# A change to a kernel

A Trainium2 kernel in raw Bass. Each change is traced through the code before it is run; then its result is given, and at the end why.

## The inputs

From the reference program:

~~~python
D_MODEL = 1024
BATCH = 1
SEQ = 512
DEPTH = 2
N_MIXERS = 3
HEAD_DIM = 64
DIFF_HEADS = D_MODEL // (2 * HEAD_DIM)
ATTN_QBLOCK = 128
DIL_HEADS = D_MODEL // HEAD_DIM
DIL_PATTERNS = ((128, 1), (512, 4), (2048, 16))
DIL_QBLOCK = 64
RWKV_HEADS = D_MODEL // HEAD_DIM
DECAY_LORA = 64
AAA_LORA = 64
GATE_LORA = 128
MEM_LEN = 256
XATT_HEADS = 4
D_FF = 2816
CONV_WIDTH = 3
ALPHA = (2 * DEPTH) ** 0.25
BETA = (8 * DEPTH) ** -0.25
LN_EPS = 1e-5
GN_EPS = 64e-5
NEG_INF = -1e30
N_A = len(range(0, DEPTH, N_MIXERS))
N_B = len(range(1, DEPTH, N_MIXERS))
N_C = len(range(2, DEPTH, N_MIXERS))
DEPTH_2 = 1
CHUNK = 64
GLA_HEADS = 4
GLA_DK = 64
GLA_DV = 128
GLA_GATE_RANK = 16
GLA_TAU = 16.0
ATT_HEADS = 8
ATT_DH = 64
IDX_HEADS = 8
IDX_DH = 32
TOPK_MAX = 256
Q_BLOCK = CHUNK
REL_BUCKETS = 32
REL_MAX_DIST = 128
N_GROUPS = 4
EXPERTS_PER_GROUP = 8
N_EXPERTS = N_GROUPS * EXPERTS_PER_GROUP
EXPERT_TOPK = 2
D_EXPERT = 128
EPS = 1e-6
GLA_QK_W = GLA_HEADS * GLA_DK
def setup_inputs(seed=0):
    out = dict(first_inputs(seed))
    for name, value in second_inputs(seed + 1).items():
        if name != "x":
            out[name + "_2"] = value
    return out
def setup_inputs(seed=0):
    import zlib
    import numpy as np
    out = dict(_drawn_inputs(seed))
    spreads = {}
    factors = {'diff_lambda': 5.7,
     'diff_subln': 3.174,
     'ffn_conv_b': 3.189,
     'g_gla_2': 10.674,
     'g_q_2': 8.0,
     'g_k_2': 8.0,
     'b_rg_2': 26.809,
     'b_re_2': 17.576,
     'rel_bias_2': 4.168,
     'g_ffn_2': 2.86}
    for name, (base, spread) in spreads.items():
        noise = np.random.default_rng([zlib.crc32(name.encode()), seed]).standard_normal(out[name].shape)
        drawn = base * np.exp(spread * noise) if base else spread * noise
        out[name] = jnp.asarray(drawn.astype(out[name].dtype))
    for name, factor in factors.items():
        out[name] = (out[name] * factor).astype(out[name].dtype)
    return out
~~~

## The kernel

This version passes the check below. Parts that the changes do not touch are left out, as marked.

~~~python
import math
from contextlib import ExitStack
import numpy as np
import concourse.bass as bass
from concourse import mybir
F32 = mybir.dt.float32
F32R = mybir.dt.float32r
I32 = mybir.dt.int32
ALU = mybir.AluOpType
ACT = mybir.ActivationFunctionType
AX_X = mybir.AxisListType.X
P = 128
T = 512
TT = T // P
D = 1024
KC = D // P
# ... lines 17 to 19 left out
UC = 256
# ... lines 21 to 28 left out
EXPERTS, GROUPS, PER_GROUP = 32, 4, 8
TILES = 7
# ... lines 31 to 55 left out
    def at(self):
        return slice(self.base, self.base + 1) if self.reg is None or self.step == 0 else bass.ds(self.v, 1)
def tables():
    f = np.float32
    eye = np.eye(P, dtype=f)
    half = np.zeros((P, P), f)
# ... lines 62 to 65 left out
    idx = np.tile(np.arange(PER_GROUP, dtype=f), 16)
    const = np.concatenate([eye, half, np.full((P, P), 1 / D, f), np.full((P, P), 1 / P, f), later, rep,
# ... lines 68 to 89 left out
    spare_rows = np.zeros((P, TILES, PER_GROUP + 1), f)
    spare_rows[:, :, PER_GROUP] = T + t[:, None] + P * np.arange(TILES)[None, :]
    return {"one_row": np.ones((1, T), f), "zeros": np.zeros((P, D), f), "spare_rows": spare_rows, "const": const, "route": route, "diff_bias": diff_bias.astype(f), "dil_bias": dil_bias,
            "inv_slope": inv_slope, "onehot": onehot}
def program(nc, a, out):
    with ExitStack() as ctx:
        base = (nc.sbuf_base + 31) // 32 * 32
        def at(name, kb, shape, dt=F32):
            return nc.alloc_sbuf_tensor_at(name, shape, dt, offset=base + int(kb * 1024))
        def sem(name):
            return ctx.enter_context(nc.semaphore(name))
# ... lines 101 to 103 left out
        raw = at("raw", 48, [P, 2, KC, UC])
        wh = at("wh", 64, [P, 2, KC, UC], F32R)
# ... lines 106 to 119 left out
        A0 = 146
# ... lines 121 to 145 left out
        x_v = at("x_v", A0 + 32, [P, 2, D])
# ... lines 147 to 169 left out
        e_tok = at("e_tok", A0 + 16, [P, TT, D])
# ... lines 171 to 174 left out
        m_tmp = at("m_tmp", A0 + 49, [P, TT, GROUPS, PER_GROUP])
        m_e = at("m_e", A0 + 49.5, [P, 5, TT, PER_GROUP])
        m_g = at("m_g", A0 + 50.25, [P, 16, TT])
        m_oh = at("m_oh", A0 + 50.5, [P, 3, TT, GROUPS])
        p_w = at("p_w", A0 + 50.75, [P, 192])
        p_row = at("p_row", A0 + 51.5, [P, TT], I32)
        p_group = at("p_group", A0 + 51.75, [P, 3], I32)
        e_cw = at("e_cw", A0 + 52, [P, TILES, PER_GROUP + 1])
        m_cw = at("m_cw", A0 + 52.5, [P, TT, PER_GROUP + 1])
        p_token = at("p_token", A0 + 52.75, [P, TILES], I32)
        e_sg = at("e_sg", A0 + 53, [P, 2, 2, P])
        e_hid = at("e_hid", A0 + 55, [P, 2, 2, P])
        e_rows = at("e_rows", A0, [P, 2, D])
        e_xh = at("e_xh", 16, [P, 2, KC, P], F32R)
        e_xl = at("e_xl", 24, [P, 2, KC, P], F32R)
        e_hh = at("e_hh", 32, [P, 2, PER_GROUP, P], F32R)
# ... lines 191 to 198 stand in the diff
        s_e3 = at("s_e3", A0 + 4, [P, 2, T])
        s_pt = at("s_pt", A0, [P, 2, T])
        s_z02 = at("s_z02", A0 + 54, [P, 2, T])
        gate_a = at("gate_a", A0 + 38, [P, KC, T])
        gate_b = at("gate_b", A0 + 14, [P, KC, T])
        gh = at("gh", 114, [P, TT, T], F32R)
        gl = at("gl", 122, [P, TT, T], F32R)
        sh = at("sh", 130, [P, TT, T], F32R)
        sl = at("sl", 138, [P, TT, T], F32R)
        s_z13 = (at("s_z13a", 136, [P, T]), at("s_z13b", 144, [P, T]))
        g_st = at("g_st", 130, [P, 2, 8, P])
        i_r = at("i_r", 142, [P, 2, T])
        ps = ctx.enter_context(nc.psum_tensor("ps", [P, 8, T], F32))
        flat = ps[:, :, :].rearrange("p b n -> p (b n)")
        sorted_x = nc.dram_tensor("sorted_x", [TILES * P, D], F32).ap()
        sorted_cw = nc.dram_tensor("sorted_cw", [TILES * P, PER_GROUP + 1], F32).ap()
        sorted_r = nc.dram_tensor("sorted_r", [TILES * P, D], F32).ap()
# ... lines 216 to 238 left out
        UNITS = 191
        raw_in = [sem("raw_in0"), sem("raw_in1")]
        hi_done, lo_done = sem("hi_done"), sem("lo_done")
        chunk_done = sem("chunk_done")
        drained = [sem("drained0"), sem("drained1")]
        rows_landed = [sem(f"rows_landed{n}") for n in range(4)]
        tables_in, p_in, m_in, lam_in, zs_out = (sem(n) for n in ("tables_in", "p_in", "m_in", "lam_in", "zs_out"))
        zc_out, mean_mm, keep_mm = sem("zc_out"), sem("mean_mm"), sem("keep_mm")
        z_line = sem("z_line")
        lam_step = sem("lam_step")
        xh_ready, xl_ready = sem("xh_ready"), sem("xl_ready")
        scaled, sq_done, acc_s_done, acc_q_done = sem("scaled"), sem("sq_done"), sem("acc_s_done"), sem("acc_q_done")
        stat_mm, ln_act, ln_dve = sem("stat_mm"), sem("ln_act"), sem("ln_dve")
        cent, nrm, z_ready = sem("cent"), sem("nrm"), sem("z_ready")
        d_qk, d_scored, d_negm, d_exp, d_rec, d_mix = (sem("d_" + n) for n in ("qk", "scored", "negm", "exp", "rec", "mix"))
        d_half, d_tr, d_ptr, d_pv, d_osb, d_st, d_ln, d_on, d_z = (
            sem("d_" + n) for n in ("half", "tr", "ptr", "pv", "osb", "st", "ln", "on", "z"))
        ah_ready, al_ready = sem("ah_ready"), sem("al_ready")
        lbias_in = sem("lbias_in")
        l_qk, l_scored, l_negm, l_exp, l_rec, l_mix, l_tr, l_ptr, l_pv, l_ah, l_al = (
            sem("l_" + n) for n in ("qk", "scored", "negm", "exp", "rec", "mix", "tr", "ptr", "pv", "ah", "al"))
        mh_done, ml_done = sem("mh_done"), sem("ml_done")
        x_qk, x_max, x_negm, x_exp, x_rec, x_mix, x_tr, x_ptr, x_pv, x_ah, x_al = (
            sem("x_" + n) for n in ("qk", "max", "negm", "exp", "rec", "mix", "tr", "ptr", "pv", "ah", "al"))
        sm_done, wi_tr, wi_s, i_qk, i_relu, i_acc, i_cut, i_mask, i_edge = (
            sem(n) for n in ("sm_done", "wi_tr", "wi_s", "i_qk", "i_relu", "i_acc", "i_cut",
                             "i_mask", "i_edge"))
        wa_in, g_mm, g_abs, g_la, g_ex, g_kd, g_state, g_o, g_sq, g_st_mm, g_ln, g_n, g_y, \
            g_hh, g_ll = (sem(n) for n in ("wa_in", "g_mm", "g_abs", "g_la", "g_ex", "g_kd",
                                           "g_state", "g_o", "g_sq", "g_st_mm", "g_ln", "g_n", "g_y", "g_hh",
                                           "g_ll"))
        q_sq, q_mm, q_ln, q_n = (sem("q_" + n) for n in ("sq", "mm", "ln", "n"))
        lines_in = [sem("lines_in0"), sem("lines_in1")]
        gated = sem("gated")
        s_bm, s_qk, s_scored, s_negm, s_exp, s_rec, s_mix, s_tr, s_ptr, s_pv, s_hh, s_ll = (
            sem("s_" + n) for n in ("bm", "qk", "scored", "negm", "exp", "rec", "mix", "tr", "ptr", "pv", "hh", "ll"))
# ... lines 275 to 281 stand in the diff
        r_in = [sem("r_in0"), sem("r_in1")]
        o_out = [sem("o_out0"), sem("o_out1")]
        f_cd, f_left, f_gd, f_hh, f_hl = (sem("f_" + n) for n in ("c", "left", "g", "hh", "hl"))
        NORM_AT = [(n + 1, 3 * n + 3) for n in range(6)] + [(6, 20), (8, 22)]
        MEAN, SQUARE, VAR, RSTD = 4, 5, 6, 7
        MIXED = 7
        def dil_units(pg, j):
            first = 6 + 9 * (pg // 2) + 4 * (pg % 2) + j
            if pg < DIL_H // 2 - 1 and j < 3:
                return [(Lin(U_ATT[1] + first), pg + 1, j, None)]
            if pg >= DIL_H // 2 - 2:
                return []
            group = pg // 2 + 1
            if pg % 2 == 0:
                return [(Lin(U_ATT[1] + first), None, 0, group)]
            return [(Lin(U_ATT[1] + first + k), None, k + 1, group) for k in range(2)]
# ... lines 298 to 309 left out
        def s_e(n, hd):
            return s_e012[:, n % 4, hd] if n % 4 < 3 else s_e3[:, hd]
        def s_z(p, hd):
            return s_z13[hd][:] if p % 2 else s_z02[:, hd]
        def i_m(i, a, b):
            row = P * (i * (i + 1) // 2)
            return i_mask_of[:, row + a:row + b]
        HIDDEN, DOWN = 0, 1
        PAIRS = PER_GROUP // 2
        EXPERT_PAIRS = TILES * PAIRS
        EXPERT_UNITS = []
        for g in range(EXPERT_PAIRS + 2):
            if g < EXPERT_PAIRS:
                EXPERT_UNITS += [(HIDDEN, g, half) for half in range(2)]
# ... lines 324 to 329 stand in the diff
                return [(tile + 1, q - 1)]
            return []
        def hidden_bank(g):
            return ps[:, (0, 1, 7)[g % 3]]
        def gates_and_ups(g):
            return hidden_bank(g).rearrange("p (e s n) -> p s e n", e=2, s=2)
        def turned_after(v):
            turned = []
            for back in (1, 2):
                if v >= back:
                    kind, g, half = EXPERT_UNITS[v - back]
                    if kind == HIDDEN and half == 1 and (back == 1) == (g == EXPERT_PAIRS - 1):
                        turned.append(g)
            return turned
# ... lines 344 to 350 left out
        def emptied(eng, u):
            eng.wait_ge(drained[slot_of(u)], (u.half() * 2 + 2).v)
        def over(eng, u0, n, body, peel=2):
# ... lines 354 to 357 left out
            if pairs > 1:
                with eng.Fori(0, pairs) as i:
# ... lines 360 to 368 left out
        def _(sp):
            def load(u, *parts):
# ... lines 371 to 373 left out
                for dst, src in parts:
                    sp.dma_start(dst(s), src).then_inc(raw_in[s], 16)
            def square(u, w, col, k0=0, kcs=KC):
# ... lines 377 to 379 left out
                load(u, (lambda s: raw[:, s, 0:h, :], w3[:, k0:k0 + h, cols]),
                     (lambda s: raw[:, s, h:kcs, :], w3[:, k0 + h:k0 + kcs, cols]))
            def pair(u, w, c0, c1):
                w3 = w.rearrange("(k p) n -> p k n", p=P)
                load(u, (lambda s: raw[:, s, :, 0:P], w3[:, :, bass.ds(c0, P)]),
                     (lambda s: raw[:, s, :, P:UC], w3[:, :, bass.ds(c1, P)]))
# ... lines 386 to 389 left out
            square(Lin(1), qkv, D)
# ... lines 391 to 396 left out
            def diff_unit(u):
                square(Lin(u), qkv, u // 3 * UC + u % 3 * D)
# ... lines 399 to 401 left out
            def after_attention(layer, w_o):
# ... lines 403 to 405 left out
                sp.dma_start(memory_in[:], a["mem"]).then_inc(m_in, 16)
# ... lines 407 to 425 left out
            def dil_load(u, pg, p, group):
                if group is None:
                    pair(u, lqkv, 3 * p * D + pg * P, (3 * p + 1) * D + pg * P)
                else:
                    square(u, lqkv, (3 * p + 2) * D + group * UC)
            sp.wait_ge(x_ptr, TT)
            sp.dma_start(l_bias[:], a["dil_bias"]).then_inc(lbias_in, 16)
            sp.dma_start(inv_slope, a["inv_slope"]).then_inc(lbias_in, 16)
# ... lines 434 to 442 left out
            load(Lin(U_SM), (lambda s: raw[:, s, :, 0:40], w3[:, :, C_KI:C_KI + 40]),
                 (lambda s: raw[:, s, :, 64:80], w3[:, :, C_AL:C_AL + 16]))
# ... lines 445 to 459 left out
            for n, (u, col) in enumerate(((U_QB, C_QB), (U_KB, C_KB), (U_VB, C_VB))):
# ... lines 461 to 476 left out
            line_bias(2)
            square(Lin(U_GB), w_in, C_GB)
            line_bias(3)
            for k in range(1, 4):
                square(Lin(U_GB + k), w_in, C_GB + k * UC)
            br_g = a["w_br_gla_2"][0].rearrange("(k p) n -> p k n", p=P)
            br_s = a["w_br_att_2"][0].rearrange("(k p) n -> p k n", p=P)
            over(sp, U_BR, KC, lambda u, k: load(
                u, (lambda s: raw[:, s, 0:4, 0:P], br_g[:, :, bass.ds((k * P).v, P)]),
                (lambda s: raw[:, s, 4:8, 0:P], br_s[:, :, bass.ds((k * P).v, P)])))
            over(sp, U_OUT, 4, lambda u, k: square(u, a["w_out_2"][0], (k * UC).v))
            w_gate = a["w_gate_2"][0].rearrange("e (p k) n -> p e k n", k=KC)
            w_up = a["w_up_2"][0].rearrange("e (p k) n -> p e k n", k=KC)
# ... lines 490 to 503 stand in the diff
                if tile >= 2:
                    sp.wait_ge(e_xtr, 2 * (tile - 1))
                sp.dma_start(e_rows[:, tile % 2, :], sorted_x[tile * P:(tile + 1) * P, :]
                             ).then_inc(lines_in[tile % 2], 16)
            def residual_rows(tile):
                if tile >= 2:
                    sp.wait_ge(y_sb, tile - 1)
                sp.dma_start(e_res[:, tile % 2, :], sorted_r[tile * P:(tile + 1) * P, :]).then_inc(r_in[tile % 2], 16)
            sp.wait_ge(chunk_done, 2 * U_OUT)
            sp.wait_ge(b_sum, KC)
            expert_weights(0, 0)
            expert_weights(1, 0)
            sp.dma_start(m_rb[:, 0:EXPERTS], a["b_re_2"].to_broadcast([P, EXPERTS])).then_inc(route_in, 16)
            sp.dma_start(m_rb[:, EXPERTS:36], a["b_rg_2"].to_broadcast([P, GROUPS])).then_inc(route_in, 16)
            load(Lin(U_RT),
                 (lambda s: raw[:, s, :, 0:EXPERTS], a["w_re_2"][0].rearrange("(k p) n -> p k n", p=P)),
                 (lambda s: raw[:, s, :, EXPERTS:36], a["w_rg_2"][0].rearrange("(k p) n -> p k n", p=P)))
            sp.wait_ge(lo_done, U_RT)
            expert_weights(2, 0)
            sp.wait_ge(z_ready, KC * 8)
# ... lines 524 to 532 stand in the diff
            over_group = [sp.value_load(p_group[0:1, n:n + 1], min_val=0, max_val=GROUPS - 1)
# ... lines 534 to 543 stand in the diff
                    expert_weights(v, tile if tile < GROUPS else over_group[tile - GROUPS])
        @block.gpsimd
# ... lines 546 to 554 stand in the diff
                assert (last - first) % 2 == 0 and first % 2 == 0
                with pool.Fori(0, (last - first) // 2) as i:
                    low(Lin(first, 2, i), n)
                    low(Lin(first + 1, 2, i), n)
            lows(0, U_GA + 2)
            for n in range(SHARED_STEPS):
                p, i = n // TT, n % TT
                w, z0 = P * (i + 1), ZC - P * i
                if i == 0:
                    pool.wait_ge(lines_in[p % 2], 32 * (p // 2) + 32)
                if n == 0:
                    pool.wait_ge(i_mask, TT)
                    pool.wait_ge(g_ll, TT)
                for hd in range(2):
# ... lines 569 to 576 left out
            lows(U_OUT, UNITS - 1)
            low(Lin(UNITS - 1))
# ... lines 579 to 587 left out
            for t in range(TT):
                pool.wait_ge(x_row, t + 1)
                pool.indirect_dma_start(sorted_r, bass.IndirectOffsetOnAxis(ap=p_row[:, t:t + 1], axis=0),
                                        x_tok[t][:], None).then_inc(r_sent, 16)
            pool.wait_ge(p_step, 21)
            for tile in range(TILES):
                pool.wait_ge(y_sb, tile + 1)
                pool.indirect_dma_start(out, bass.IndirectOffsetOnAxis(ap=p_token[:, tile:tile + 1], axis=0),
                                        e_y[:, tile % 2, :], None).then_inc(o_out[tile % 2], 16)
            for b in range(2):
                pool.wait_ge(o_out[b], 16 * ((TILES + 1 - b) // 2))
        @block.scalar
        def _(act):
            def high(u, n=UC):
                s = slot_of(u)
                if u.step == 0 and u.base >= UNITS:
                    return
# ... lines 605 to 611 stand in the diff
                act.wait_ge(chunk_done, (u * 2 + (j + 1)).v)
            def copy_half(u, j, dst, func=ACT.Copy, scale=1.0):
                done(u, j)
                act.activation(dst(j), bank(j), func, scale=scale).then_inc(drained[slot_of(u)], 1)
            def copy_out(u, dst, func=ACT.Copy, scale=1.0):
                copy_half(u, 0, dst, func, scale)
                high(u + 2)
                copy_half(u, 1, dst, func, scale)
            def exp_and_ln():
                act.preload_act_table_set("natural_log_exp_and_others")
            exp_and_ln()
            for c in range(KC):
                act.wait_ge(rows_landed[c // 2], 16)
                act.activation(xh[:, c], X[:, c], ACT.Copy).then_inc(xh_ready, 1)
# ... lines 626 to 631 left out
            act.activation(subln8, par[:, 0, R_SUBLN:R_SUBLN + 1], ACT.Copy, scale=1 - LAMBDA_INIT)
            def bias_line():
                act.wait_ge(z_line, 2)
                for j in range(2):
                    act.activation(zline[:, j * T:(j + 1) * T], ps[0:8, 5 + j], ACT.Copy).then_inc(z_line, 1)
# ... lines 637 to 650 left out
            def diff_copy(n):
# ... lines 652 to 655 left out
                act.activation(d_pt[:, h % 2, :, i * P:(i + 1) * P],
                               ps[:, 6 + n % 2].rearrange("p (k q) -> p k q", k=TT), ACT.Copy).then_inc(d_ptr, 1)
            def diff_head(h, stage):
                if stage == 0:
# ... lines 660 to 662 left out
                    act.activation(d_o[:], ps[:, 2], ACT.Copy).then_inc(d_osb, 1)
# ... lines 664 to 671 left out
                else:
                    act.wait_ge(d_on, h + 1)
                    act.activation(ps[:, 3], t2[:, 0], ACT.Copy, scale=subln8).then_inc(d_z, 1)
                    act.wait_ge(d_z, h + 1)
                    act.activation(ah[:, h], ps[:, 3], ACT.Copy).then_inc(ah_ready, 1)
            def diff_step(n):
# ... lines 678 to 689 left out
                for stage, after in enumerate((6, 7, 9)):
# ... lines 691 to 705 left out
            def dil_project(u, pg, p, group):
                if group is None:
# ... lines 708 to 720 left out
            def dil_copy(n, turn):
# ... lines 722 to 724 left out
                act.activation(l_pt[:, n % 2, turn], ps[:, flip_bank(n, turn)], ACT.Copy).then_inc(l_ptr, 1)
            def dil_high(pg):
                act.wait_ge(l_pv, TT * pg + TT)
                act.activation(ah[:, pg], ps[:, 2], ACT.Copy).then_inc(l_ah, 1)
            def dil_step(n, units):
# ... lines 730 to 743 left out
                for k, (u, pg, p, group) in enumerate(units):
                    if k == 0 and group is None:
# ... lines 746 to 750 left out
                    if group is None:
# ... lines 752 to 754 left out
            def norm(n, g_row, b_row=None, keep=False, memory=None):
# ... lines 756 to 771 left out
                for c in range(KC):
# ... lines 773 to 778 left out
                    if b_row is None:
                        act.activation(z, t2[:, c % 2], ACT.Copy, scale=par[:, 0, g_row + c:g_row + c + 1]
# ... lines 781 to 790 left out
                    else:
                        act.activation(xh[:, c], z, ACT.Copy).then_inc(xh_ready, 1)
# ... lines 793 to 818 left out
            def memory(layer):
                for b in range(4):
                    act.wait_ge(m_in, 16 * layer + 16)
                    act.activation(mh[:, 2 * b:2 * b + 2, :], memory_in[:, 2 * b:2 * b + 2, :], ACT.Copy
                                   ).then_inc(mh_done, 1)
            def after_attention(layer):
# ... lines 825 to 840 left out
                def memory_unit(k):
                    u = Lin(u0 + k)
                    if k < 4:
                        done(u, 0)
                        act.activation(x_k[:, 2 * k], bank(0)[:, 0:M], ACT.Copy).then_inc(drained[slot_of(u)], 1)
                    done(u, 1)
                    high(u + 2)
                    if k < 4:
                        act.activation(x_k[:, 2 * k + 1], bank(1)[:, 0:M], ACT.Copy).then_inc(drained[slot_of(u)], 1)
# ... lines 850 to 852 left out
                def queries(u, k):
                    for j in range(2):
# ... lines 855 to 857 left out
                        act.activation(x_q[:, (k * 2 + j).at(), :], ps[:, j:j + 1],
                                       ACT.Copy).then_inc(drained[slot_of(u)], 1)
                over(act, U_MQ[layer], 4, queries)
                for i in range(TT + 2):
# ... lines 862 to 871 left out
                    if i >= 2:
# ... lines 873 to 875 left out
                        act.activation(x_pt[:, :, (i - 2) * P:(i - 1) * P],
                                       flat[:, s:s + 1024].rearrange("p (k q) -> p k q", k=8), ACT.Copy
                                       ).then_inc(x_ptr, 1)
                for c in range(KC):
                    act.wait_ge(x_pv, KC * layer + c + 1)
                    act.activation(ah[:, c], ps[:, 4 + c % 4], ACT.Copy).then_inc(x_ah, 1)
# ... lines 882 to 884 left out
                for part, width in enumerate(HIDDEN_PARTS):
                    def hidden(u, k):
# ... lines 887 to 896 left out
                        act.activation(ah[:, k.at(), :], f_y[:, b:b + 1], ACT.Copy).then_inc(f_hh, 1)
# ... lines 898 to 907 left out
            act.wait_ge(lbias_in, 32)
            for unit in dil_first():
                dil_project(*unit)
            for n, (pg, j) in enumerate(DIL_STEPS):
# ... lines 912 to 918 left out
            def unit(u, dst, func=ACT.Copy, scale=1.0):
# ... lines 920 to 925 left out
            act.activation(sm_t[0:80, :], ps[0:80, 0, :], ACT.Copy).then_inc(sm_done, 1)
            done(Lin(U_SM), 1)
            high(Lin(U_SM + 2))
            act.activation(i_k[:], ps[:, 1], ACT.Copy).then_inc(drained[s], 1)
            act.sem_inc(drained[s], 1)
            act.wait_ge(wi_tr, 1)
            act.activation(wi_row, ps[:, 4, 0:32].rearrange("p (t n) -> p t n", t=TT), ACT.Copy, scale=1 / 16
# ... lines 933 to 942 left out
            for k in range(2):
                u = Lin(U_VA + k)
                for j in range(2):
# ... lines 946 to 948 left out
                    act.activation(g_v[:, 2 * j:2 * j + 2, k * UC:(k + 1) * UC],
                                   bank(j).rearrange("p (t n) -> p t n", t=2), ACT.Copy
# ... lines 951 to 972 left out
            def gla_squares(h):
# ... lines 974 to 976 left out
                act.activation(zz[:, h % 2], ps[:, 4 + h], ACT.Copy).then_inc(g_sq, 1)
# ... lines 978 to 987 left out
            def gla_high(h):
                act.wait_ge(g_y, h + 1)
                act.activation(gh[:, h], zz[:, h % 2], ACT.Copy).then_inc(g_hh, 1)
# ... lines 991 to 1002 left out
            def shared_values(k, j):
                u = Lin(U_VB + k)
                done(u, j)
                act.activation(s_v[:, 2 * j:2 * j + 2, k * UC:(k + 1) * UC],
                               bank(2 * k + j).rearrange("p (t n) -> p t n", t=2), ACT.Copy
# ... lines 1008 to 1034 left out
            def shared_copy(n, hd):
# ... lines 1036 to 1039 left out
                act.activation(s_pt[:, hd, 0:w], ps[:, 6 + hd, 0:w], ACT.Copy).then_inc(s_ptr, 1)
            def gate_raw(u, k, j):
# ... lines 1042 to 1047 left out
                act.activation(dst, bank(j), ACT.Copy).then_inc(drained[slot_of(u)], 1)
# ... lines 1049 to 1056 left out
            for n in range(SHARED_STEPS + 2):
# ... lines 1058 to 1062 left out
                if n >= TT + 2 and n % TT == 2:
                    p = n // TT - 1
                    act.wait_ge(s_pv, TT * p + TT)
                    act.activation(sh[:, p], ps[:, 2 + p % 2], ACT.Copy).then_inc(s_hh, 1)
# ... lines 1067 to 1069 left out
            act.activation(sh[:, 3], ps[:, 3], ACT.Copy).then_inc(s_hh, 1)
# ... lines 1071 to 1074 left out
                    act.activation(raw_gate, raw_gate, ACT.Sigmoid).then_inc(gated, 1)
            for k in range(1, 4):
                gate(Lin(U_GB + k), k)
                gate_late(k - 1)
            gate_late(3)
            gate_late(4)
            def branch(u, k, n=P):
                done(u, 1)
                high(u + 2, n)
                act.wait_ge(b_sum, (k + 1).v)
                act.activation(xh[:, k.at(), :], zz[:, k.base % 2:k.base % 2 + 1, :], ACT.Copy).then_inc(xh_ready, 1)
            over(act, U_BR, KC - 2, branch)
            for k in range(KC - 2, KC):
                branch(Lin(U_BR + k), Lin(k), UC)
# ... lines 1089 to 1098 stand in the diff
            done(Lin(U_RT), 0)
            act.activation(rt_t[:], ps[0:36, 0, :], ACT.Copy).then_inc(r_act, 1)
            for t in range(TT):
                act.wait_ge(p_mm, t + 1)
                b = (4, 6, 2, 4)[t]
                act.activation(e_tok[:, t, :], ps[:, b:b + 2].rearrange("p b n -> p (b n)"), ACT.Copy).then_inc(r_act, 1)
            for t in range(TT):
                act.wait_ge(x_turn, t + 1)
                b = (6, 2, 4, 6)[t]
                act.activation(x_tok[t][:], ps[:, b:b + 2].rearrange("p b n -> p (b n)"), ACT.Copy).then_inc(x_row, 1)
            act.wait_ge(r_step, 6)
            act.activation(m_oh[:, 2], m_oh[:, 1], ACT.Exp).then_inc(r_act, 1)
            act.wait_ge(r_step, 20)
            act.activation(m_g[:, 7], m_g[:, 6], ACT.Exp).then_inc(r_act, 1)
            expert_high(2)
            act.wait_ge(chunk_done, 2 * UNITS)
            expert_high(3)
            def take_turn(tile, half):
                act.wait_ge(e_xtr, 2 * tile + half + 1)
                act.activation(e_xh[:, tile % 2, 4 * half:4 * half + 4], ps[:, 6].rearrange("p (c q) -> p c q", q=P),
                               ACT.Copy).then_inc(e_xhi, 1)
            def hidden_silu(g):
                if g >= 2:
                    act.wait_ge(e_prod, 2 * (g - 1))
# ... lines 1123 to 1128 stand in the diff
                take_turn(*turn)
            for v in range(1, len(EXPERT_UNITS) + 1):
                kind, g, half = EXPERT_UNITS[v - 1]
                act.wait_ge(e_done, v)
                if kind == HIDDEN and half == 1:
                    hidden_silu(g)
                for turned in turned_after(v - 1):
                    hidden_high(turned)
                for turn in turns_after(kind, g, half):
                    take_turn(*turn)
                if v + 3 < len(EXPERT_UNITS):
                    expert_high(v + 3)
        @block.vector
        def _(dve):
# ... lines 1143 to 1151 left out
            for c in range(KC):
                dve.wait_ge(xh_ready, c + 1)
                dve.tensor_tensor(xl[:, c], X[:, c], xh[:, c].bitcast(F32), ALU.subtract).then_inc(xl_ready, 1)
# ... lines 1155 to 1161 left out
            dve.tensor_tensor(neglam, lam_e[:, 1:2], lam_e[:, 0:1], ALU.subtract).then_inc(lam_step, 1)
            own(lam_step, 6)
            dve.tensor_scalar(neglam, neglam, LAMBDA_INIT, None, ALU.subtract).then_inc(lam_step, 1)
# ... lines 1165 to 1195 left out
            def diff_step(n):
# ... lines 1197 to 1208 left out
                if n >= 10 and (n - 10) % TT == 0:
                    h = (n - 10) // TT
                    dve.wait_ge(ah_ready, h + 1)
                    dve.tensor_tensor(al[:, h], ps[:, 3], ah[:, h].bitcast(F32), ALU.subtract).then_inc(al_ready, 1)
# ... lines 1213 to 1216 left out
            def dil_values(u, p, group):
                for j in range(2):
                    done(u, j)
                    dve.tensor_copy(l_v[:, group % 2, p, 2 * j:2 * j + 2, :], bank(j).rearrange("p (t n) -> p t n", t=2)
# ... lines 1221 to 1242 left out
            def dil_low(pg):
                dve.wait_ge(l_ah, pg + 1)
                dve.tensor_tensor(al[:, pg], ps[:, 2], ah[:, pg].bitcast(F32), ALU.subtract).then_inc(l_al, 1)
            def dil_step(n, units):
# ... lines 1247 to 1253 left out
                for u, pg, p, group in units:
                    if group is not None:
                        dil_values(u, p, group)
# ... lines 1257 to 1297 left out
            def norm(n, rms=False, keep=False):
                event, on_act = NORM_AT[n]
                def centre(c):
                    dve.tensor_tensor(X[:, c], X[:, c], ps[:, MEAN], ALU.subtract).then_inc(cent, 1)
# ... lines 1302 to 1311 left out
                for c in range(KC + 1):
# ... lines 1313 to 1321 left out
                    if e >= 0 and not keep:
                        dve.wait_ge(xh_ready, KC * event + e + 1)
                        dve.tensor_tensor(xl[:, e], e_z[:, e] if n == 7 else ps[:, 2 + e % 2], xh[:, e].bitcast(F32),
                                          ALU.subtract).then_inc(xl_ready, 1)
            def after_attention(layer):
# ... lines 1327 to 1332 left out
                for b in range(4):
                    dve.wait_ge(mh_done, 4 * layer + b + 1)
                    dve.tensor_tensor(ml[:, 2 * b:2 * b + 2, :], memory_in[:, 2 * b:2 * b + 2, :],
                                      mh[:, 2 * b:2 * b + 2, :].bitcast(F32), ALU.subtract).then_inc(ml_done, 1)
# ... lines 1337 to 1366 left out
                for c in range(KC):
                    dve.wait_ge(x_ah, KC * layer + c + 1)
                    dve.tensor_tensor(al[:, c], ps[:, 4 + c % 4], ah[:, c].bitcast(F32), ALU.subtract).then_inc(x_al, 1)
# ... lines 1370 to 1373 left out
                for part, width in enumerate(HIDDEN_PARTS):
                    def hidden(u, k):
# ... lines 1376 to 1390 left out
                        dve.tensor_tensor(al[:, k.at(), :], f_y[:, b:b + 1], ah[:, k.at(), :].bitcast(F32), ALU.subtract
# ... lines 1392 to 1400 left out
            for u, pg, p, group in dil_first():
                if group is not None:
                    dil_values(u, p, group)
            for n, (pg, j) in enumerate(DIL_STEPS):
# ... lines 1405 to 1443 left out
            for j in range(2):
                dve.wait_ge(g_abs, 5 + j)
                dve.scalar_tensor_tensor(out=g_a[:, 2 * j:2 * j + 2, :], in0=ps[:, 4 + j].rearrange("p (t n) -> p t n", t=2),
                                         scalar=0.0, in1=g_d[:, 2 * j:2 * j + 2, :], op0=ALU.min, op1=ALU.subtract
# ... lines 1448 to 1471 left out
            def gla_low(h):
                dve.wait_ge(g_hh, h + 1)
                dve.tensor_tensor(gl[:, h], zz[:, h % 2], gh[:, h].bitcast(F32), ALU.subtract).then_inc(g_ll, 1)
            for first in (0, 2):
                for h in (first, first + 1):
                    gla_scale(h)
                gla_low(first)
                gla_low(first + 1)
# ... lines 1480 to 1501 left out
            def shared_low(p):
                dve.wait_ge(s_hh, p + 1)
                dve.tensor_tensor(sl[:, p], ps[:, 2 + p % 2], sh[:, p].bitcast(F32), ALU.subtract).then_inc(s_ll, 1)
# ... lines 1505 to 1513 left out
            def branch(u, k):
                s, b = slot_of(u), k.base % 2
                if k.step == 0 and k.base == 0:
                    dve.wait_ge(gated, KC + 2)
                for j in range(2):
                    done(u, j)
                    dve.tensor_tensor(t2[:, j:j + 1], (gate_a, gate_b)[j][:, k.at(), :],
                                      ps[:, j:j + 1], ALU.mult).then_inc(drained[s], 1)
                own(drained[s], u.half() * 2 + 2)
                dve.tensor_tensor(zz[:, b], t2[:, 0], t2[:, 1], ALU.add).then_inc(b_sum, 1)
                dve.wait_ge(xh_ready, (k + (KC * MIXED + 1)).v)
                dve.tensor_tensor(xl[:, k.at(), :], zz[:, b:b + 1], xh[:, k.at(), :].bitcast(F32), ALU.subtract
                                  ).then_inc(xl_ready, 1)
            over(dve, U_BR, KC, branch)
            dve.memset(ps[:, 3], 0.0).then_inc(acc_q_done, 1)
# ... lines 1529 to 1535 stand in the diff
                    expert_low(k - 1)
            norm(7, rms=True)
            dve.wait_ge(route_in, 16 * (1 + 2 * TILES) + 48)
            done(Lin(U_RT), 1)
            dve.tensor_tensor(m_lg[:], bank(1)[:, 0:TT * 36].rearrange("p (t n) -> p t n", t=TT),
                              m_rb[:].unsqueeze(1).to_broadcast([P, TT, 36]), ALU.add).then_inc(drained[U_RT % 2], 1)
            own(drained[U_RT % 2], U_RT + 1)
            dve.sem_inc(drained[U_RT % 2], 1)
            idx = idx8.rearrange("p (t n) -> p t n", n=PER_GROUP)[:, 0:TT, :]
            groups = m_lg[:, :, EXPERTS:36]
            def over_last(x, n):
                return x.unsqueeze(2).to_broadcast([P, TT, n])
            def first_of(value, hot, best, low, n, at_step):
# ... lines 1549 to 1614 left out
            dve.tensor_tensor(m_oh[:, 1], groups, over_last(m_g[:, 0], GROUPS), ALU.subtract).then_inc(r_step, 1)
            logits = m_lg[:, :, 0:EXPERTS].rearrange("p t (g e) -> p t g e", g=GROUPS)
            hot4 = g_hot.unsqueeze(3).to_broadcast([P, TT, GROUPS, PER_GROUP])
# ... lines 1618 to 1620 left out
            first_of(m_e[:, 0], m_e[:, 1], m_g[:, 4], m_g[:, 1], PER_GROUP, 8)
# ... lines 1622 to 1624 left out
            first_of(m_e[:, 2], m_e[:, 3], m_g[:, 5], m_g[:, 1], PER_GROUP, 14)
            own(r_step, 19)
            dve.tensor_tensor(m_g[:, 6], m_g[:, 5], m_g[:, 4], ALU.subtract).then_inc(r_step, 1)
# ... lines 1628 to 1640 left out
            for n, share in ((1, 10), (3, 11)):
                dve.tensor_tensor(m_e[:, n], m_e[:, n], over_last(m_g[:, share], PER_GROUP), ALU.mult).then_inc(r_step, 1)
            dve.tensor_copy(m_cw[:, :, PER_GROUP], consts[:, 48:48 + TT]).then_inc(r_step, 1)
            own(r_step, 28)
            dve.tensor_tensor(m_cw[:, :, 0:PER_GROUP], m_e[:, 1], m_e[:, 3], ALU.add).then_inc(r_step, 1)
            expert_low(2)
            expert_low(3)
            def sorted_low(tile, half):
                dve.wait_ge(e_xhi, 2 * tile + half + 1)
                c = slice(4 * half, 4 * half + 4)
                dve.tensor_tensor(e_xl[:, tile % 2, c], ps[:, 6].rearrange("p (c q) -> p c q", q=P),
                                  e_xh[:, tile % 2, c].bitcast(F32), ALU.subtract).then_inc(e_xlo, 1)
            def hidden_product(g):
                tile, q = g // PAIRS, g % PAIRS
                if g == 0:
                    dve.wait_ge(cw_in, 16)
                    dve.tensor_copy(p_token[:], e_cw[:, :, PER_GROUP]).then_inc(p_step, 1)
# ... lines 1658 to 1664 left out
            def hidden_low(g):
                two = slice(g % PAIRS * 2, g % PAIRS * 2 + 2)
                dve.wait_ge(e_hhi, g + 1)
                dve.tensor_tensor(e_hl[:, g // PAIRS % 2, two], ps[:, 4 + g % 2, 0:2 * P].rearrange("p (e n) -> p e n", e=2),
                                  e_hh[:, g // PAIRS % 2, two].bitcast(F32), ALU.subtract).then_inc(e_hlo, 1)
# ... lines 1670 to 1679 left out
            for v in range(1, len(EXPERT_UNITS) + 1):
                kind, g, half = EXPERT_UNITS[v - 1]
                if kind == HIDDEN and half == 1:
# ... lines 1683 to 1685 left out
                for turn in turns_after(kind, g, half):
                    sorted_low(*turn)
                if kind == DOWN and g % PAIRS == PAIRS - 1:
                    result_rows(v, g // PAIRS)
                if v + 3 < len(EXPERT_UNITS):
                    expert_low(v + 3)
        @block.tensor
        def _(pe):
# ... lines 1694 to 1702 left out
            def triple(dst, stat_h, stat_l, mov_h, mov_l, first, last):
                pe.matmul(dst, stat_h, mov_h, start=first, stop=False)
                pe.matmul(dst, stat_l, mov_h, start=False, stop=False)
                return pe.matmul(dst, stat_h, mov_l, start=False, stop=last)
            def columns(u, hi, lo, kcs=KC, width=T, ready=None, count=2):
                s = begin(u)
                def product(j, kc):
# ... lines 1710 to 1712 left out
                    mm = triple(ps[:, j, 0:width], wh[:, s, kc, cols], wl[:, s, kc, cols],
# ... lines 1714 to 1729 left out
            def rows_of(u, s, t, hi, lo, halves=1, bank=0):
# ... lines 1731 to 1734 left out
                for kc in range(KC):
                    mm = triple(ps[:, bank + j, side * UC:(side + 1) * UC],
                                hi[:, kc, t * P:(t + 1) * P], lo[:, kc, t * P:(t + 1) * P], wh[:, s, kc], wl[:, s, kc],
# ... lines 1738 to 1740 left out
            def quarter(u, group, q):
# ... lines 1742 to 1744 left out
                if group is not None:
# ... lines 1746 to 1751 left out
                for kc in range(4 * (q % 2), 4 * (q % 2) + 4):
                    mm = triple(ps[:, j], wh[:, s, kc, cols], wl[:, s, kc, cols], xh[:, kc], xl[:, kc],
# ... lines 1754 to 1842 left out
            def dil_mix(n):
                pg, j = n // TT, n % TT
                group = pg // 2 % 2
# ... lines 1846 to 1848 left out
                for k in range(6):
                    for hd in range(2):
                        cols = slice(64 * (2 * (pg % 2) + hd), 64 * (2 * (pg % 2) + hd) + 64)
                        value = l_v[:, group, 0, k, cols] if k < TT else l_v[:, group, k - 3, j, cols]
# ... lines 1853 to 1857 left out
            def dil_step(n, units):
                dil_scores(n)
                for q in range(TT):
                    if units:
                        u, _, _, group = units[0]
                        quarter(u, group, q)
                    if n >= 2 and q < 3:
                        dil_flip(n - 2, q)
                for u, _, _, group in units[1:]:
                    for q in range(TT):
                        quarter(u, group, q)
                if n >= 2:
                    dil_mix(n - 2)
            def dilated(ready):
                for unit, (u, _, _, group) in enumerate(dil_first()):
                    if group is None:
# ... lines 1874 to 1878 left out
                for n, (pg, j) in enumerate(DIL_STEPS):
# ... lines 1880 to 1894 left out
            def after_attention(layer):
# ... lines 1896 to 1908 left out
                first = split_ready(n0 + 1)
                over(pe, U_MQ[layer], 4, lambda u, k: columns(u, xh, xl, ready=first if k.base == 0 else None))
# ... lines 1911 to 1945 left out
                for part, width in enumerate(HIDDEN_PARTS):
                    first = split_ready(n0 + 2) if part == 0 else None
                    over(pe, u0, width, lambda u, k: columns(u, xh, xl, ready=first if k.base == 0 else None))
# ... lines 1949 to 2095 left out
            def branch(u, k):
                s = begin(u)
                for j, (hi, lo) in enumerate(((gh, gl), (sh, sl))):
                    for kc in range(4):
                        if kc == 0:
                            free(u, j)
                        mm = triple(ps[:, j], wh[:, s, 4 * j + kc, 0:P], wl[:, s, 4 * j + kc, 0:P],
# ... lines 2103 to 2105 left out
            first = split_ready(MIXED)
            over(pe, U_OUT, 4, lambda u, k: columns(u, xh, xl, ready=first if k.base == 0 else None))
# ... lines 2108 to 2127 left out
            pe.wait_ge(route_in, 16 * (1 + 2 * TILES) + 48)
# ... lines 2129 to 2131 left out
            def ranks(first, n):
                return ps[:, 0, first * GROUPS:(first + n) * GROUPS].rearrange("p (t g) -> p t g", g=GROUPS)
# ... lines 2134 to 2139 left out
            for t in range(TT):
# ... lines 2141 to 2146 left out
                tr.then_inc(x_turn, 1)
# ... lines 2148 to 2155 left out
            def hidden(v, g, half):
                m, tile = v % 4, g // PAIRS
                by_k = [w[m][:].rearrange("p (s k n) -> p k s n", s=4, k=4) for w in (e_wh, e_wl)]
                pe.wait_ge(e_lo, v + 1)
                if g % PAIRS == 0:
# ... lines 2161 to 2170 left out
            def down(v, g):
                m, tile, q = v % 4, g // PAIRS, g % PAIRS
                pe.wait_ge(e_lo, v + 1)
# ... lines 2174 to 2176 left out
                for part in range(2):
                    for e in range(2):
                        cols = slice(e * D + part * T, e * D + (part + 1) * T)
                        mm = triple(ps[:, 2 + part], e_hh[:, tile % 2, 2 * q + e], e_hl[:, tile % 2, 2 * q + e],
                                    e_wh[m][:, cols], e_wl[m][:, cols], q == 0 and e == 0, q == PAIRS - 1 and e == 1)
# ... lines 2182 to 2192 left out
            for v, (kind, g, half) in enumerate(EXPERT_UNITS):
                if kind == HIDDEN:
# ... lines 2195 to 2199 left out
                for turn in turns_after(kind, g, half):
# ... lines 2201 to 2219 left out
def kernel(**inputs):
# ... lines 2221 to 2229 left out
    for name, value in host.items():
        arrays[f"in_{name}"] = value
        aps[name] = nc.dram_tensor(f"in_{name}", value.shape, mybir.dt.from_np(value.dtype), kind="ExternalInput").ap()
    out = nc.dram_tensor("out", (T + TILES * P, D), F32, kind="ExternalOutput").ap()
    program(nc, aps, out)
    result = run_bass_kernel_spmd(nc, [arrays], core_ids=[0])
    return result.results[0]["out"][0:T].reshape(1, T, D)
~~~

## The check

Each version is built for the chip and then run in the instruction-level simulator with its race detector on. The run must end, and the outputs must be finite and agree with the reference within bounds. A version can fail by a data race, a semaphore race, a deadlock, NaN or inf, wrong values, a read of memory that it has not written, or a refusal by the build. The simulator fills memory that was never written with NaN and refuses most reads of bytes that still belong to an earlier tile.

## Change 1, to the kernel above

~~~diff
--- before.py
+++ after.py
@@ -191,8 +191,8 @@
         e_hl = at("e_hl", 40, [P, 2, PER_GROUP, P], F32R)
         e_y = at("e_y", 102, [P, 2, D])
         e_res = at("e_res", 0, [P, 2, D])
-        x_tok = [at(f"x_tok{n}", kb, [P, D]) for n, kb in enumerate((102, 106, A0 + 8, A0 + 12))]
-        e_raw = [at(f"e_raw{n}", kb, [P, 2 * D]) for n, kb in enumerate((114, 138, 56, 48))]
+        x_tok = [at(f"x_tok{n}", kb, [P, D]) for n, kb in enumerate((102, 106, 36, 44))]
+        e_raw = [at(f"e_raw{n}", kb, [P, 2 * D]) for n, kb in enumerate((114, 138, 56, 48, 8, A0 + 8, A0 + 16, A0 + 24))]
         e_wh = [at(f"e_wh{n}", kb, [P, 2 * D], F32R) for n, kb in enumerate((122, A0 + 32, 72, 64))]
         e_wl = [at(f"e_wl{n}", kb, [P, 2 * D], F32R) for n, kb in enumerate((130, A0 + 40, 88, 80))]
         s_e012 = at("s_e012", 102, [P, 3, 2, T])
@@ -275,7 +275,7 @@
         b_sum = sem("b_sum")
         route_in, r_step, r_act, p_mm, p_step = (sem(n) for n in ("route_in", "r_step", "r_act", "p_mm", "p_step"))
         x_sent, cw_sent, cw_in = (sem(n) for n in ("x_sent", "cw_sent", "cw_in"))
-        e_in = [sem(f"e_in{n}") for n in range(4)]
+        e_in = [sem(f"e_in{n}") for n in range(4)] + [raw_in[0], raw_in[1], lbias_in, m_in]
         e_hi, e_lo, e_done, e_xtr, e_xhi, e_xlo, e_silu, e_prod, e_htr, e_hhi, e_hlo = (
             sem("e_" + n) for n in ("hi", "lo", "done", "xtr", "xhi", "xlo", "silu", "prod", "htr", "hhi", "hlo"))
         y_sb, x_turn, x_row, r_sent = (sem(n) for n in ("y_sb", "x_turn", "x_row", "r_sent"))
@@ -324,6 +324,10 @@
             if g >= 2:
                 EXPERT_UNITS.append((DOWN, g - 2, 0))
         TURNS = [(tile, half) for tile in range(TILES) for half in range(2)]
+        RAWS = len(e_raw)
+        WEIGHTS_BEFORE = (0, 0, 0, 0, (UNITS + 1) // 2 * 32, UNITS // 2 * 32, 32, 32)
+        def weights_in(eng, v):
+            eng.wait_ge(e_in[v % RAWS], WEIGHTS_BEFORE[v % RAWS] + 32 * (v // RAWS) + 32)
         def turns_after(kind, g, half):
             tile, q = g // PAIRS, g % PAIRS
             if kind == HIDDEN and q in (1, 2) and half == 1 and tile < TILES - 1:
@@ -490,14 +494,14 @@
             w_down = a["w_down_2"][0].rearrange("e p n -> p e n")
             def expert_weights(v, group):
                 kind, g, half = EXPERT_UNITS[v]
-                m, first = v % 4, group * PER_GROUP + g % PAIRS * 2
+                m, first = v % RAWS, group * PER_GROUP + g % PAIRS * 2
                 if kind == HIDDEN:
                     to = e_raw[m][:].rearrange("p (e s k n) -> p s e k n", e=2, s=2, k=4)
                     parts = [(to[:, n], w[:, bass.ds(first, 2), 4 * half:4 * half + 4, :]) for n, w in enumerate((w_gate, w_up))]
                 else:
                     parts = [(e_raw[m][:, k * D:(k + 1) * D], w_down[:, bass.ds(first + k, 1), :]) for k in range(2)]
-                if v >= 4:
-                    sp.wait_ge(e_lo, v - 3)
+                if v >= RAWS:
+                    sp.wait_ge(e_lo, v - RAWS + 1)
                 for dst, src in parts:
                     sp.dma_start(dst, src).then_inc(e_in[m], 16)
             def sorted_rows(tile):
@@ -524,9 +528,14 @@
             sp.dma_start(route[:], a["route"]).then_inc(route_in, 16)
             sp.wait_ge(lo_done, U_RT + 1)
             expert_weights(3, 0)
+            sp.wait_ge(x_turn, TT)
+            for v in range(4, 6):
+                expert_weights(v, 0)
             sp.wait_ge(x_sent, 16 * TT)
             for tile in range(2):
                 sorted_rows(tile)
+            for v in range(6, 12):
+                expert_weights(v, EXPERT_UNITS[v][1] // PAIRS)
             sp.wait_ge(cw_sent, 16 * TT)
             sp.dma_start(e_cw[:], sorted_cw.rearrange("(s p) e -> p s e", p=P)).then_inc(cw_in, 16)
             sp.wait_ge(p_step, 20)
@@ -534,10 +543,10 @@
                           for n in range(TILES - GROUPS)]
             for v, (kind, g, half) in enumerate(EXPERT_UNITS):
                 tile = g // PAIRS
-                if v >= 4:
-                    if kind == HIDDEN and g % PAIRS == 0 and half == 0 and 1 <= tile < TILES - 1:
+                if v >= 12:
+                    if kind == HIDDEN and g % PAIRS == 1 and half == 0 and 1 <= tile < TILES - 1:
                         sorted_rows(tile + 1)
-                    if kind == HIDDEN and g % PAIRS == 2 and half == 1:
+                    if kind == DOWN and g % PAIRS == PAIRS - 1:
                         if tile == 0:
                             sp.wait_ge(r_sent, 16 * TT)
                         residual_rows(tile)
@@ -546,9 +555,10 @@
         def _(pool):
             def low(u, n=UC):
                 s = slot_of(u)
-                pool.wait_ge(hi_done, (u + 1).v)
+                pool.wait_ge(hi_done, (u * 2 + 1).v)
                 pool.tensor_tensor(wl[:, s, 0:4, 0:n], raw[:, s, 0:4, 0:n], wh[:, s, 0:4, 0:n].bitcast(F32),
                                    ALU.subtract)
+                pool.wait_ge(hi_done, (u * 2 + 2).v)
                 pool.tensor_tensor(wl[:, s, 4:8, 0:n], raw[:, s, 4:8, 0:n], wh[:, s, 4:8, 0:n].bitcast(F32),
                                    ALU.subtract).then_inc(lo_done, 1)
             def lows(first, last, n=UC):
@@ -605,7 +615,8 @@
                 act.wait_ge(raw_in[s], (u.half() * 32 + 32).v)
                 if u.base >= 2:
                     act.wait_ge(chunk_done, (u * 2 + -2).v)
-                act.activation(wh[:, s, :, 0:n], raw[:, s, :, 0:n], ACT.Copy).then_inc(hi_done, 1)
+                act.activation(wh[:, s, 0:4, 0:n], raw[:, s, 0:4, 0:n], ACT.Copy).then_inc(hi_done, 1)
+                act.activation(wh[:, s, 4:8, 0:n], raw[:, s, 4:8, 0:n], ACT.Copy).then_inc(hi_done, 1)
             def bank(j):
                 return ps[:, j]
             def done(u, j):
@@ -1089,10 +1100,10 @@
             exp_and_ln()
             def expert_high(v):
                 m = v % 4
-                act.wait_ge(e_in[m], 32 * (v // 4) + 32)
+                weights_in(act, v)
                 if v >= 4:
                     act.wait_ge(e_done, v - 3)
-                act.activation(e_wh[m][:], e_raw[m][:], ACT.Copy).then_inc(e_hi, 1)
+                act.activation(e_wh[m][:], e_raw[v % RAWS][:], ACT.Copy).then_inc(e_hi, 1)
             residual(U_OUT, 7, expert_high)
             norm(7, R_GFFN)
             s = U_RT % 2
@@ -1123,6 +1134,8 @@
                 act.activation(e_sg[:, g % 2], gates_and_ups(g)[:, 0], ACT.Silu).then_inc(e_silu, 1)
             def hidden_high(g):
                 act.wait_ge(e_htr, g + 1)
+                if g == PAIRS:
+                    act.wait_ge(r_sent, 16 * TT)
                 act.activation(e_hh[:, g // PAIRS % 2, g % PAIRS * 2:g % PAIRS * 2 + 2],
                                ps[:, 4 + g % 2, 0:2 * P].rearrange("p (e n) -> p e n", e=2), ACT.Copy).then_inc(e_hhi, 1)
             for turn in TURNS[0:2]:
@@ -1529,7 +1542,7 @@
             def expert_low(v):
                 m = v % 4
                 dve.wait_ge(e_hi, v + 1)
-                dve.tensor_tensor(e_wl[m][:], e_raw[m][:], e_wh[m][:].bitcast(F32), ALU.subtract).then_inc(e_lo, 1)
+                dve.tensor_tensor(e_wl[m][:], e_raw[v % RAWS][:], e_wh[m][:].bitcast(F32), ALU.subtract).then_inc(e_lo, 1)
             for k in range(4):
                 update(Lin(U_OUT + k), Lin(k), None, 7)
                 if 1 <= k <= 2:
~~~

### Trace

1. The hunks, in order.
   - `x_tok[2..3]` move to 36 and 44 KiB, and `e_raw` grows from four to eight slots.
   - `e_in` gains `raw_in[0]`, `raw_in[1]`, `lbias_in` and `m_in`.
   - `RAWS`, `WEIGHTS_BEFORE` and `weights_in` are new.
   - `expert_weights` indexes by `RAWS` and waits `e_lo >= v-7`.
   - SP prefetches v=4..11. `sorted_rows` moves to q==1, and `residual_rows` moves to DOWN q==3.
   - `low` waits on `hi_done` twice, and `high` is split into two activations.
   - `expert_high` and `expert_low` read `e_raw[v % RAWS]`.
   - `hidden_high(PAIRS)` waits on `r_sent`.

2. Byte map. One raw slot is 2·1024·4 = 8 KiB. The slots cover 114–122, 138–146, 56–64, 48–56, 8–16, 154–162, 162–170 and 170–178 (A0 = 146). `e_rows` covers 146–154, `e_res` 0–8, `e_wh[1]` 178–186, and `m_tmp` starts at 195. No two of these overlap. `e_tok` (162–178) lies exactly under slots 6 and 7. The old `x_tok[2..3]` bytes (154–162) are now slot 5.

3. Does slot 6 or 7 overwrite `e_tok` early? SP runs `sp.wait_ge(x_sent, 16 * TT)` before the loop from v=6. That is the full count of the four token scatters, which read `e_tok`. By the Trainium skill's DMA page only the full 16 per DMA shows that everything has completed, and the wait is for all 64. This closes.

4. Do slots 4 and 5 overwrite live data? The tensors formerly at 8–16 and 154–162 are declared in lines left out, apart from the old `x_tok`. SP waits `x_turn >= 4`, raised by the last residual-row transpose on PE. The skill's PE page says matmuls complete in program order, so earlier PE reads have ended too. `x_tok[2..3]` are no longer at 154. The printed lines show no later reader of those bytes; the hidden declarations are not guessed at.

5. New `x_tok[2]` is 36–40 and `x_tok[3]` is 44–48. `e_hh` is [P,2,8,128]: half 0 at 32–36, half 1 at 36–40. `e_hl` is 40–44 and 44–48. Tile 0 (g=0..3) therefore writes only first halves. Tile 1 begins at g=4 = `PAIRS`, where ACT waits `r_sent >= 64`, so all four residual scatters have read `x_tok`. `hidden_low(4)` on DVE waits `e_hhi >= 5`, which follows that ACT instruction. Both overlaps are ordered. The earlier tenant of 36–48 is declared out of sight. `x_tok[2]` is written after `act.wait_ge(x_turn, 3)`, behind PE's router products.

6. Can the `r_sent` wait hang? Pool issues those scatters after `x_row`, which ACT raises before any `hidden_high`. Pool reaches its `y_sb` waits only afterwards. There is no cycle.

7. Reused semaphores. U_RT is the last unit, so units 0..190 use slot 0 96 times and slot 1 95 times. At two DMAs of 16 each that is 3072 and 3040, and the constants give (192//2)·32 = 3072 and (191//2)·32 = 3040. `lbias_in` has two printed DMAs, giving 32, and ACT waits for 32. `m_in` gets 16 per `after_attention(layer)`; ACT waits `16 * layer + 16`, which gives 32 for two layers. All match.

8. Can new increments satisfy an old wait on these semaphores? The last wait on `raw_in` is `high(U_RT)`. SP passes `lo_done >= U_RT + 1` before v=4, and Pool raises that after `hi_done`, hence after ACT's wait. The `lbias_in` and `m_in` waits precede it on ACT. On one slot, v=12 follows `e_lo >= 5`, after unit 4 was converted and so after its wait. Unit 4 waits for 3104 on slot 4, unit 12 for 3136, unit 6 for 64. There is no mixed counting.

9. Slot recycling, run by hand. v=8 uses slot 0 and waits `e_lo >= 1`; v=11 waits `e_lo >= 4`; v=83 uses slot 3 and waits `e_lo >= 76`, so unit 75 (also slot 3) has been lowered. `e_lo` rises when DVE has read `e_raw`, and DVE waited `e_hi`, so ACT has read it as well. `e_wh` and `e_wl` keep v%4 with the unchanged `e_done` wait.

10. Does the prefetch deadlock? SP now holds at `e_lo >= 4` before loading `e_cw`. `expert_low(2)` and `(3)` come on DVE before `hidden_product(0)`, the printed waiter on `cw_in`. They need `expert_high(2)` and `(3)`, which need slots 2 and 3, already issued, plus `r_step`, `chunk_done` and the router work. None of these needs SP's later `e_cw` load in the printed lines. The hold ends.

11. Unit order: v=0..3 are g=0,1; then hidden g sits at 3g−2 and 3g−1, and DOWN g at 3g+6 up to the drained tail. So v=10,11 are g=4, loaded with group 1, and v=12 is DOWN 2. The prefetch uses `EXPERT_UNITS[v][1] // PAIRS`, the right group below `GROUPS`. The main loop resumes at 12, so each unit loads once.

12. `sorted_rows(tile+1)` now falls at v=12·tile+1: 13 for tile 1, 61 for tile 5, all at or above 12. Its turn is at half 1 of the same pair, v=12·tile+2. SP issues it before weights 12·tile+1, whose wait is `e_lo >= 12·tile-6`. Its own wait, `e_xtr >= 2·tile`, covers turns made during tile−2 or at the start. There is no circular wait.

13. `residual_rows(t)` falls at DOWN 4t+3. For t=0 that is v=15 and for t=5 v=75; the drained tail puts t=6 at v=83. For t≥2 it waits `y_sb >= t-1`, the result of tile t−2, whose weights were issued a full tile earlier. The `r_sent` wait still precedes the t=0 read of `sorted_r`. Order holds.

14. Split `high`: two increments per unit. Pool's first half waits 2u+1 and reads chunks 0–3; its second waits 2u+2 and reads 4–7. ScalarE's queue is strict FIFO on the skill's pages, so count 2u+1 belongs to the first half. `lo_done` still follows both halves, because Pool raises it after 2u+2. Any waiter on `hi_done` in PE's omitted `begin` cannot be seen. `Lin` doubling is already used in `(u * 2 + -2).v`.

15. Operands: the new activations and subtractions keep their types, memories and partition start. `RAWS`, `UNITS` and the reused semaphores are defined before use.

16. Weighing: no fault was found in the printed lines. The riskiest access is `x_tok[2..3]` under the second halves of `e_hh` and `e_hl`; `act.wait_ge(r_sent, 16 * TT)` at `g == PAIRS` closes it. The residual risk is a hidden tenant of 8–16 or 154–162, or an unseen `hi_done` waiter. The forecast is a pass.

Verdict before the run: it passes the check (chance of passing: 80 in 100).

### Result

The version passed the check. It also gave the right result on a Trainium2 chip.

## Why change 1 passed

A near version failed with a data race:

~~~text
RaceCondition: Single-core race (core 0)
READ(sorted_r) without proper synchronization with prior op WRITE(sorted_r) that updates r_sent to 16, but this READ only waited on r_sent >= 0. Both are SDMA packets (numbered per (queue, engine) ring, over the whole run, in the order their producers registered them): prior is packet #8 on SWDGE queue 0 (qPoolDynamic) engine 0; current is packets on HWDGE queue of SP (qSPDynamicHW) engines 0,1,2,3,4,5,6,7,8,9,10,11,12,13,14,15 (#479 on engine 0): different DMA queues, and nothing but a waited semaphore orders packets across queues. Remedy: wait the earlier DMA's semaphore before issuing the l [cut]
[cut]
~~~

From that version to this one:

~~~diff
--- before.py
+++ after.py
@@ -536,5 +536,5 @@
                 sorted_rows(tile)
             for v in range(6, 12):
-                expert_weights(v, 0)
+                expert_weights(v, EXPERT_UNITS[v][1] // PAIRS)
             sp.wait_ge(cw_sent, 16 * TT)
             sp.dma_start(e_cw[:], sorted_cw.rearrange("(s p) e -> p s e", p=P)).then_inc(cw_in, 16)
@@ -547,5 +547,5 @@
                     if kind == HIDDEN and g % PAIRS == 1 and half == 0 and 1 <= tile < TILES - 1:
                         sorted_rows(tile + 1)
-                    if kind == DOWN and g % PAIRS == 1:
+                    if kind == DOWN and g % PAIRS == PAIRS - 1:
                         if tile == 0:
                             sp.wait_ge(r_sent, 16 * TT)
~~~

The `sorted_r` scatters run on Pool's queue and the `e_res` loads on SP's, so only a waited semaphore orders them; the message and the Trainium skill's DMA page both say so. SP's only wait is `sp.wait_ge(r_sent, 16 * TT)`, inside `if tile == 0:`, reached only in the main loop for v ≥ 12.

This version tests `g % PAIRS == PAIRS - 1`. Tile 0 then triggers at DOWN 3, v=15, so the wait runs before every residual load.

The near version tested `g % PAIRS == 1`. Tile 0 would trigger at DOWN 1, v=9, which the new `if v >= 12:` skips. Both the wait and tile 0's load vanish. The first load is then tile 1's at DOWN 5, v=21: likely the read that the message reports as having "only waited on r_sent >= 0".

ACT's own `r_sent` wait does not help there. It sits in `hidden_high(4)`, which runs in ACT's trip v=14, ahead of `expert_high(17)`. Of the `e_lo` counts, only 18 or more would carry it to SP. Before v=21 SP has waited for just `e_lo >= 13`, at v=20.

The trace in hindsight. Step 13 decided it: "For t=0 that is v=15", with the `r_sent` wait ahead of the first `sorted_r` read. Recounting gives 15, 75 and 83. Step 4 is false in one clause: besides the old `x_tok`, `gate_b = at("gate_b", A0 + 14, [P, KC, T])` is printed and covers 160–176 KiB, so it reaches into slot 5. Its printed readers, the in-place Sigmoid of ACT's `gate_late(4)` and the products in DVE's `branch`, which first waits `gated >= KC + 2`, are covered by `sp.wait_ge(b_sum, KC)` ahead of the expert loads, so the step's conclusion stands.

Step 3 rested on the left-out Pool lines that raise `x_sent`; steps 4 and 5 on earlier tenants of 8–16, 154–162 and 36–48 KiB that are declared in left-out lines; step 14 on unseen waiters on `hi_done`. The simulator pass settles these for the checker. On the chip the right result is reported, which shows no harm in that run, not an order.

To carry over. When a prefetch raises the first trip of a loop, check that each one-time wait or load keyed to an early tile still falls in a trip that runs; here DOWN 1 is v=9, below 12, while DOWN 3 is v=15.
